# A change to a kernel

A Trainium2 kernel in Tile for eight cores. Each change is traced through the code before it is run; then its result is given, and at the end why.

## The inputs

From the reference program:

~~~python
D_MODEL = 1024
BATCH = 1
SEQ = 1024
DEPTH = 2
N_META = 16
CHUNK = 64
N_PAD = (-N_META) % CHUNK
DN_HEADS = 4
DN_HEAD_DIM = 128
DN_WIDTH = DN_HEADS * DN_HEAD_DIM
SC_GROUPS = 4
SC_WIDTH = D_MODEL - DN_WIDTH
MIX_WIDTH = DN_WIDTH + SC_WIDTH
DN_CONV = 3
SC_CONV = 3
D_FF = ((-(-8 * D_MODEL // 3) + 255) // 256) * 256
RMS_EPS = 1e-6
L2_EPS = 1e-6
IN_SIZES = (3 * DN_WIDTH, DN_WIDTH, 2 * DN_HEADS, 2 * DN_HEADS, SC_WIDTH, SC_WIDTH, SC_WIDTH)
IN_WIDTH = 4 * DN_WIDTH + 4 * DN_HEADS + 3 * SC_WIDTH
kernel_name = "hymba_gdn_shortconv_encoder"
_drawn_inputs = setup_float32
def setup_float32(seed: int = 0) -> dict:
    key = jax.random.key(0)
    ks = jax.random.split(key, 16)
    f32 = jnp.float32
    x = jax.random.normal(ks[0], (BATCH, SEQ, D_MODEL), f32)
    meta_tokens = jax.random.normal(ks[1], (N_META, D_MODEL), f32)
    norm1_w = 1.0 + 0.01 * jax.random.normal(ks[2], (DEPTH, D_MODEL), f32)
    w_in = jax.random.normal(ks[3], (DEPTH, D_MODEL, IN_WIDTH), f32) * D_MODEL ** -0.5
    conv_qkv_w = jax.random.normal(ks[4], (DEPTH, DN_CONV, 3 * DN_WIDTH), f32) * DN_CONV ** -0.5
    a_log = jnp.log(jax.random.uniform(ks[5], (DEPTH, 2, DN_HEADS), f32, minval=1.0, maxval=16.0))
    dt = jnp.exp(jax.random.uniform(ks[6], (DEPTH, 2, DN_HEADS), f32,
                                    minval=math.log(1e-3), maxval=math.log(1e-1)))
    dt_bias = dt + jnp.log(-jnp.expm1(-dt))
    dn_norm_w = 1.0 + 0.01 * jax.random.normal(ks[7], (DEPTH, DN_HEAD_DIM), f32)
    sc_conv_w = jax.random.normal(ks[8], (DEPTH, SC_CONV, SC_WIDTH), f32) * SC_CONV ** -0.5
    w_out = jax.random.normal(ks[9], (DEPTH, MIX_WIDTH, D_MODEL), f32) * MIX_WIDTH ** -0.5
    norm2_w = 1.0 + 0.01 * jax.random.normal(ks[10], (DEPTH, D_MODEL), f32)
    w_gate_up = jax.random.normal(ks[11], (DEPTH, D_MODEL, 2 * D_FF), f32) * D_MODEL ** -0.5
    w_down = jax.random.normal(ks[12], (DEPTH, D_FF, D_MODEL), f32) * D_FF ** -0.5
    final_norm_w = 1.0 + 0.01 * jax.random.normal(ks[13], (D_MODEL,), f32)
    return {"x": x, "meta_tokens": meta_tokens, "norm1_w": norm1_w, "w_in": w_in,
            "conv_qkv_w": conv_qkv_w, "a_log": a_log, "dt_bias": dt_bias,
            "dn_norm_w": dn_norm_w, "sc_conv_w": sc_conv_w, "w_out": w_out,
            "norm2_w": norm2_w, "w_gate_up": w_gate_up, "w_down": w_down,
            "final_norm_w": final_norm_w}
def setup_float32(seed=0):
    import zlib
    import numpy as np
    out = dict(_drawn_inputs(seed))
    spreads = {}
    factors = {'meta_tokens': 2.865,
     'norm1_w': 3.116,
     'dn_norm_w': 8.0,
     'norm2_w': 6.153,
     'final_norm_w': 5.486}
    for name, (base, spread) in spreads.items():
        noise = np.random.default_rng([zlib.crc32(name.encode()), seed]).standard_normal(out[name].shape)
        drawn = base * np.exp(spread * noise) if base else spread * noise
        out[name] = __import__('jax').numpy.asarray(drawn.astype(out[name].dtype))
    for name, factor in factors.items():
        out[name] = (out[name] * factor).astype(out[name].dtype)
    return out
def setup_inputs():
    return {k: jnp.asarray(v).astype(jnp.bfloat16) for k, v in setup_float32(0).items()}
~~~

## The kernel

This version passes the check below.

~~~python
import contextlib
import ml_dtypes
import numpy as np
import concourse.bass as bass
from concourse import mybir
ACT = mybir.ActivationFunctionType
ALU = mybir.AluOpType
BF = mybir.dt.bfloat16
F32 = mybir.dt.float32
ALLC = ("core_a", "core_b", "hbm")
GROUPS = [list(range(8))]
NT = 130
NO = 132
NB = 10
DQ = 4
DFF = 2816
EPS = 1e-6
def input_shard_spec():
    return {"x": (None, ALLC, None), "meta_tokens": (ALLC, None)}
def _tables():
    P, F = np.meshgrid(np.arange(128), np.arange(128), indexing="ij")
    core = np.zeros((8, 128, 268), np.float32)
    for r in range(8):
        isb = r >= 4
        core[r, :, 0:128] = (P >= F) if isb else (P <= F)
        core[r, :, 128:256] = (F <= P) if isb else (F >= P)
        core[r, :, 256] = 0.0 if isb else 1.0
        core[r, :, 257] = 1.0 if isb else 0.0
        core[r, :, 258:267] = 1
        core[r, 16:, 266] = 0
    fixed = np.zeros((128, 704), np.float32)
    fixed[:, 0:128] = P == F
    fixed[:, 128:256] = F > P
    for lv in range(7):
        b = 1 << lv
        m = -(((P // b) % 2 == 1) & (F // b == P // b - 1)).astype(np.float32) + (P == F)
        cols = [c for c in range(128) if (c // b) % 2 == 0]
        fixed[:, 256 + lv * 64:320 + lv * 64] = m[:, cols]
    return core, fixed.astype(ml_dtypes.bfloat16)
def kernel(tc, ins, outs):
    nc = tc.nc
    with contextlib.ExitStack() as es:
        _body(tc, nc, nc.vector, nc.scalar, nc.gpsimd, nc.tensor, ins, outs, es)
def _body(tc, nc, V, S, G, T, ins, outs, es):
    cp = es.enter_context(tc.sbuf_pool(name="cp", bufs=1))
    wp = es.enter_context(tc.sbuf_pool(name="wp", bufs=NB))
    sp = es.enter_context(tc.sbuf_pool(name="sp", bufs=2))
    pp = es.enter_context(tc.psum_pool(name="pp", bufs=5))
    pf = es.enter_context(tc.psum_pool(name="pf", bufs=3))
    pid = nc.partition_id()
    head = pid % 4
    isb_r = pid // 4
    core_n, fixed_n = _tables()
    def ps(shape, dt=F32):
        return pp.tile(shape, dt, name="ps", tag="ps")
    def pfl(shape, dt=F32):
        return pf.tile(shape, dt, name="pf", tag="pf")
    def ct(shape, dt, name, tag=None):
        return cp.tile(shape, dt, name=name, tag=tag or name)
    def order(later, earlier):
        tc.add_manual_dep(later.ins, earlier.ins.name,
                          mybir.DependencyInfo(mybir.DependencyClass.NoSync, mybir.DependencyReason.DATA),
                          reason="engine order")
    xt = ct([128, 1024], BF, "xt")
    ident_t = ct([128, 128], BF, "ident")
    fixed = ct([128, 576], BF, "fixed")
    core = ct([128, 268], F32, "core")
    mt = ct([2, 1024], BF, "mt")
    nrow = ct([16, 128], BF, "nrow")
    prow = ct([68, 128], BF, "prow")
    adt = ct([128, 2, 2], BF, "adt")
    ident_d = nc.inline_tensor(fixed_n[:, 0:128].copy(), name="ident_t")
    fixed_d = nc.inline_tensor(fixed_n[:, 128:].copy(), name="fixed_t")
    core_d = nc.inline_tensor(core_n, name="core_t")
    wba = [ct([128, 8, 16], BF, f"wba{l}") for l in range(2)]
    def load_wba(eng, l):
        eng.dma_start(out=wba[l][:], in_=ins["w_in"][l][:, 2048:2064].rearrange("(k p) c -> p k c", p=128))
    nc.sync.dma_start(out=ident_t[:], in_=ident_d[:, :])
    nc.sync.dma_start(out=xt[:], in_=ins["x"][0])
    nc.sync.dma_start(out=mt[:], in_=ins["meta_tokens"][:, :])
    nc.sync.dma_start(out=nrow[:], in_=ins["norm1_w"].rearrange("l (k p) -> (l k) p", p=128))
    load_wba(nc.sync, 0)
    nc.gpsimd.dma_start(out=core[:], in_=core_d[bass.ds(pid, 1)].rearrange("o p f -> p (o f)"))
    for j, nm in enumerate(("a_log", "dt_bias")):
        nc.gpsimd.dma_start(out=adt[:, j], in_=ins[nm].rearrange("l a b -> l (a b)").unsqueeze(0)[:, :, bass.ds(pid, 1)].rearrange("o l e -> o (l e)").broadcast_to([128, 2]))
    nc.gpsimd.dma_start(out=prow[50:68].unsqueeze(1), in_=ins["conv_qkv_w"].rearrange("l k (t h p) -> (l k t) h p", t=3, h=4)[:, bass.ds(head, 1)])
    nc.gpsimd.dma_start(out=prow[26:50], in_=ins["sc_conv_w"].rearrange("l k (t p) -> (l k t) p", p=128))
    nc.gpsimd.dma_start(out=prow[0:16], in_=ins["norm2_w"].rearrange("l (k p) -> (l k) p", p=128))
    nc.gpsimd.dma_start(out=prow[16:24], in_=ins["final_norm_w"].rearrange("(k p) -> k p", p=128))
    nc.gpsimd.dma_start(out=prow[24:26], in_=ins["dn_norm_w"][:, :])
    nc.scalar.dma_start(out=fixed[:], in_=fixed_d[:, :])
    load_wba(nc.gpsimd, 1)
    ident = ident_t[:]
    up = fixed[:, 0:128]
    lev = fixed[:, 128:576].rearrange("p (v c) -> p v c", v=7)
    tri = core[:, 0:128]
    minc = core[:, 128:256]
    isF = core[:, 256:257]
    isB = core[:, 257:258]
    valid = core[:, 258:267]
    wq_dma = []
    gates = []
    def wdma(out, in_):
        i = nc.sync.dma_start(out=out, in_=in_)
        if gates:
            tc.add_manual_dep(i.ins, gates.pop().ins.name,
                              mybir.DependencyInfo(mybir.DependencyClass.Sync, mybir.DependencyReason.DATA), reason="exchange first")
        if len(wq_dma) >= DQ:
            tc.add_manual_dep(i.ins, wq_dma[-DQ].ins.name,
                              mybir.DependencyInfo(mybir.DependencyClass.Sync, mybir.DependencyReason.DATA), reason="queue depth")
        wq_dma.append(i)
    def load_cols(src, c0, n):
        t = wp.tile([128, 4096], BF, name="w", tag="w")
        v = t[:, 0:8 * n].rearrange("p (k c) -> p k c", c=n)
        sv = src[:, c0:c0 + n].rearrange("(k p) c -> p k c", p=128)
        for q in range(4):
            wdma(v[:, q * 2:q * 2 + 2], sv[:, q * 2:q * 2 + 2])
        return v
    def load_rows(src, r0, nk):
        t = wp.tile([128, 4096], BF, name="w", tag="w")
        v = t[:, 0:nk * 1024].rearrange("p (k c) -> p k c", c=1024)
        sv = src[r0:r0 + nk * 128, :].rearrange("(k p) c -> p k c", p=128)
        for q in range(nk):
            wdma(v[:, q], sv[:, q])
        return v
    ones_c = ct([128, 128], BF, "ones_c")
    V.memset(ones_c[:], 1.0)
    ones_m = ct([128, 1], BF, "ones_m")
    V.memset(ones_m[:], 1.0 / 1024)
    ones_v = ct([128, 1], BF, "ones_v")
    V.memset(ones_v[:], 1.0 / 128)
    ones_f = ct([128, 128], F32, "ones_f")
    V.memset(ones_f[:], 1.0)
    zeros = ct([128, 128], BF, "zeros")
    V.memset(zeros[:], 0.0)
    nx = ct([128, 2], F32, "nx")
    V.memset(nx[:], 1.0)
    ox = ct([128, 8], F32, "ox")
    V.memset(ox[:], 1.0)
    p1 = ct([128, 7, 9, 128], BF, "p1")
    qkvc = ct([128, 3, 9, 128], BF, "qkvc")
    rg = ct([128, 9, 2], F32, "rg")
    rgx = rg[:, 0:8]
    ob = ct([128, 8, NO], BF, "ob")
    mbk = ct([128, 18], BF, "mbk")
    mb = ct([128, 2, 18], BF, "mb")
    first = ct([128, 4, 17], BF, "first")
    last = ct([128, 4, 17], BF, "last")
    for t in (mbk, mb, first, last):
        V.memset(t[:], 0.0)
    G.memset(rg[:, 8], 0.0)
    G.memset(qkvc[:, :, 8], 0.0)
    G.memset(ob[:], 0.0)
    identf = ct([128, 128], F32, "identf")
    V.tensor_copy(identf[:], ident)
    identh = ct([128, 128], F32, "identh")
    V.tensor_scalar(identh[:], ident, 1.0 / 16, None, ALU.mult)
    h = ct([128, 8, NT], F32, "h")
    hw = ct([128, 8, NT], BF, "hw")
    xn = ct([128, 8, NT], BF, "xn")
    sq = ct([128, 8, NT], BF, "sq")
    pn = ct([128, 16], F32, "pn")
    pc = ct([128, 68], F32, "pc")
    n1w = [pn[:, l * 8:l * 8 + 8] for l in range(2)]
    n2w = [pc[:, l * 8:8 + l * 8] for l in range(2)]
    fnw = pc[:, 16:24]
    dnw = [pc[:, 24 + l:25 + l] for l in range(2)]
    scw = [pc[:, 26 + l * 12:38 + l * 12] for l in range(2)]
    cw = [pc[:, 50 + l * 9:59 + l * 9] for l in range(2)]
    def prep(m0, n, w, N, eng=V):
        S.activation(sq[:, m0:m0 + n, 0:N], h[:, m0:m0 + n, 0:N], ACT.Square)
        i = eng.tensor_tensor(hw[:, m0:m0 + n, 0:N], h[:, m0:m0 + n, 0:N], w[:, m0:m0 + n].unsqueeze(2).broadcast_to([128, n, N]), ALU.mult)
        return i
    eA = ct([128, 2], F32, "eA")
    i_eA = S.activation(eA[:], adt[:, 0], ACT.Exp)
    dtb = ct([128, 2], F32, "dtb")
    V.tensor_copy(dtb[:], adt[:, 1])
    negA = ct([128, 2, 9], F32, "negA")
    for l in range(2):
        V.tensor_scalar(negA[:, l], valid, eA[:, l:l + 1], -1.0, ALU.mult, ALU.mult)
    p = ps([128, 16])
    T.matmul(p[:], lhsT=nrow[:], rhs=ident[0:16, 0:16], start=True, stop=True)
    V.tensor_copy(pn[:], p[:])
    p = ps([128, 8, 2])
    for k in range(8):
        T.matmul(p[:, k], lhsT=mt[:, k * 128:(k + 1) * 128], rhs=ident[0:2, 0:2], start=True, stop=True)
    V.tensor_copy(h[:, :, 128:130], p[:])
    def warm(n, after=None):
        p = pfl([128, 4, 128])
        for _ in range(n):
            i = T.matmul(p[:], lhsT=zeros[:], rhs=zeros[:].unsqueeze(1).broadcast_to([128, 4, 128]), start=True, stop=True)
            if after is not None:
                order(i, after)
    warm(4)
    for k4 in range(2):
        p = ps([128, 4, 128])
        for k in range(4):
            T.matmul(p[:, k], lhsT=xt[:, (k4 * 4 + k) * 128:(k4 * 4 + k + 1) * 128], rhs=ident, start=True, stop=True)
        V.tensor_copy(h[:, k4 * 4:k4 * 4 + 4, 0:128], p[:])
        i_hw = prep(k4 * 4, 4, n1w[0], NT)
    def seed(x, shape, name):
        yi = sp.tile(shape, mybir.dt.int32, name=name + "i", tag=name + "i")
        V.tensor_scalar(yi[:], x.bitcast(mybir.dt.int32), -0.5, float(0x5F3759DF), ALU.mult, ALU.add)
        return yi[:].bitcast(F32)
    def rsqrt_small(x, shape, name):
        y = seed(x, shape, name)
        for it in range(2):
            t = sp.tile(shape, F32, name=name + "t", tag=name + "t")
            V.scalar_tensor_tensor(t[:], y, -0.5, y, ALU.mult, ALU.mult)
            V.tensor_tensor(t[:], t[:], x, ALU.mult)
            yn = sp.tile(shape, F32, name=name + "y", tag=name + "y")
            V.scalar_tensor_tensor(yn[:], t[:], 1.5, y, ALU.add, ALU.mult)
            y = yn[:]
        return y
    def rsqrt_cols(cols, name):
        ys = [seed(x, [x.shape[0], 1], f"{name}{j}") for j, x in enumerate(cols)]
        for c in (3.0, 12.0):
            ts = []
            for j, x in enumerate(cols):
                t = sp.tile([x.shape[0], 1], F32, name=f"{name}t{j}", tag=f"{name}t{j}")
                V.tensor_scalar(t[:], ys[j], x, ys[j], ALU.mult, ALU.mult)
                ts.append(t)
            for j, x in enumerate(cols):
                yn = sp.tile([x.shape[0], 1], F32, name=f"{name}y{j}", tag=f"{name}y{j}")
                V.scalar_tensor_tensor(yn[:], ts[j][:], -c, ys[j], ALU.add, ALU.mult)
                ys[j] = yn[:]
        return ys
    def stats(N):
        p = ps([128, 2])
        for k in range(8):
            T.matmul(p[:, 0:1], lhsT=sq[:, k, 0:128], rhs=ones_m[:], start=(k == 0), stop=(k == 7))
        if N == NT:
            for k in range(8):
                T.matmul(p[0:2, 1:2], lhsT=sq[:, k, 128:130], rhs=ones_m[:], start=(k == 0), stop=(k == 7))
        V.tensor_scalar(nx[:, 0:1], p[:, 0:1], EPS, None, ALU.add)
        cols = [nx[:, 0:1]]
        if N == NT:
            V.tensor_scalar(nx[0:2, 1:2], p[0:2, 1:2], EPS, None, ALU.add)
            cols.append(nx[0:2, 1:2])
        return rsqrt_cols(cols, "n")
    def replicate(ys, N):
        p = ps([128, NT])
        T.matmul(p[:, 0:128], lhsT=ys[0].broadcast_to([128, 128]), rhs=identh[:], start=True, stop=True)
        if N == NT:
            T.matmul(p[:, 128:130], lhsT=ys[1].broadcast_to([2, 128]), rhs=identh[0:2, 0:2], start=True, stop=True)
        r = sp.tile([128, NT], F32, name="rep", tag="rep")
        V.tensor_copy(r[:, 0:N], p[:, 0:N])
        return r
    def make_xn(rep, N):
        V.tensor_tensor(xn[:, :, 0:N], hw[:, :, 0:N], rep[:, 0:N].unsqueeze(1).broadcast_to([128, 8, N]), ALU.mult)
    last_silu = None
    i_exp = []
    pool_last = []
    def silu(out, in_):
        nonlocal last_silu
        i = S.activation(out, in_, ACT.Silu)
        for e in i_exp:
            order(i, e)
        last_silu = i
        return i
    def layer(l):
        nonlocal last_silu, i_exp
        N2 = NT if l == 0 else 128
        w_in = ins["w_in"][l]
        wq = [None] * 3
        for t in (1, 0, 2):
            wq[t] = load_cols(w_in, t * 512, 512)
        wsc = [None] * 3
        for i in (1, 2):
            wsc[i] = load_cols(w_in, 2064 + i * 512, 512)
        def sm(shape, name, dt=F32, tag=None):
            return sp.tile(shape, dt, name=name, tag=tag or name, bufs=1)
        if l == 0:
            p = ps([128, 68])
            T.matmul(p[:], lhsT=prow[:], rhs=ident[0:68, 0:68], start=True, stop=True)
            V.tensor_copy(pc[:], p[:])
        dg = sm([128, 9, 128], "dg", BF)
        i_dg = G.tensor_tensor(dg[:], ident.unsqueeze(1).broadcast_to([128, 9, 128]), cw[l].unsqueeze(2).broadcast_to([128, 9, 128]), ALU.mult)
        dsp = sm([128, 1], "dsp")
        i_sp = S.activation(dsp[:], ones_f[:, 0:1], ACT.Softplus)
        order(i_sp, i_eA if last_silu is None else last_silu)
        rbk = sm([128, 8, NT], "rbk", BF, "osum")
        rb = sm([128, 8, 2, NT], "rb", BF)
        block1 = contextlib.ExitStack()
        cc = block1.enter_context(tc.collective(replica_groups=GROUPS, shared_outs=[rg[:], rbk[:], rb[:]], sems=3))
        y = stats(NT)
        p = ps([128, 2, 16])
        for k in range(8):
            T.matmul(p[:, 0], lhsT=hw[:, k, 0:128], rhs=wba[l][:, k], start=(k == 0), stop=(k == 7))
        for k in range(8):
            T.matmul(p[0:2, 1], lhsT=hw[:, k, 128:130], rhs=wba[l][:, k], start=(k == 0), stop=(k == 7))
        gsx = sp.tile([128, 8, 2], F32, name="gsx", tag="gsx")
        V.tensor_scalar(gsx[:], p[:, 0].rearrange("p (t j) -> p j t", t=2), y[0], 1.0 / 16, ALU.mult, ALU.mult)
        gsm = sp.tile([2, 8, 2], F32, name="gsm", tag="gsm")
        V.tensor_scalar(gsm[:], p[0:2, 1].rearrange("p (t j) -> p j t", t=2), y[1], 1.0 / 16, ALU.mult, ALU.mult)
        inc = cc.remote_dma_broadcast_einops(rgx, gsx[:], remote_sem=cc.sems[0], rearrange="R p S f -> S p R f")
        inc += cc.remote_dma_broadcast_einops(rg[0:16, 8], gsm[:], remote_sem=cc.sems[0], rearrange="R p S f -> S (R p) f")
        cc.wait_inc(cc.sems[0], inc, acquire=[rg[:]])
        xk = sm([128, 8, NT], "xk", BF)
        xqv = sm([128, 8, 2, NT], "xs", BF)
        rep = None
        for h0 in (0, 2):
            p = ps([128, 2, NT])
            for i in range(2):
                for k in range(8):
                    T.matmul(p[:, i], lhsT=wq[1][:, k, (h0 + i) * 128:(h0 + i + 1) * 128], rhs=hw[:, k, :], start=(k == 0), stop=(k == 7))
            if h0 == 0:
                rep = replicate(y, NT)
            V.tensor_tensor(xk[:, h0:h0 + 2], p[:], rep[:].unsqueeze(1).broadcast_to([128, 2, NT]), ALU.mult)
            S.activation(xk[:, h0 + 4:h0 + 6], xk[:, h0:h0 + 2], ACT.Copy)
        inc = cc.remote_dma_broadcast_einops(rbk[:], xk[:], remote_sem=cc.sems[1], rearrange="R p S f -> S p R f")
        cc.wait_inc(cc.sems[1], inc, acquire=[rbk[:]])
        evac, acopy = [], []
        for hd in range(4):
            p = ps([128, 2, NT])
            for i, t in enumerate((0, 2)):
                for k in range(8):
                    T.matmul(p[:, i], lhsT=wq[t][:, k, hd * 128:(hd + 1) * 128], rhs=hw[:, k, :], start=(k == 0), stop=(k == 7))
            evac.append(V.tensor_tensor(xqv[:, hd], p[:], rep[:].unsqueeze(1).broadcast_to([128, 2, NT]), ALU.mult))
            acopy.append(S.activation(xqv[:, hd + 4], xqv[:, hd], ACT.Copy))
        inc = cc.remote_dma_broadcast_einops(
            rb[:].rearrange("p r t f -> p r (t f)"), xqv[:].rearrange("p r t f -> p r (t f)"),
            remote_sem=cc.sems[2], rearrange="R p S f -> S p R f")
        cc.wait_inc(cc.sems[2], inc, acquire=[rb[:]])
        block1.close()
        make_xn(rep, NT)
        spl = sm([128, 9], "spl")
        S.activation(spl[:], rg[:, :, 1], ACT.Softplus, bias=dtb[:, l:l + 1])
        eb = sm([128, 9], "eb")
        i_eb = S.activation(eb[:], rg[:, :, 0], ACT.Exp, scale=-1.0)
        for e in acopy:
            order(e, i_eb)
        g = sm([128, 9], "g")
        i_g = V.tensor_tensor(g[:], spl[:], negA[:, l], ALU.mult)
        for e in evac:
            order(e, i_g)
        beta = sm([128, 9], "beta")
        V.tensor_scalar(eb[:], eb[:], 1.0, None, ALU.add)
        V.reciprocal(beta[:], eb[:])
        pg = ps([128, 2, 9])
        T.matmul(pg[:, 0], lhsT=tri, rhs=g[:], start=True, stop=True)
        T.matmul(pg[:, 1], lhsT=ones_f[:], rhs=g[:], start=True, stop=True)
        Gc = sm([128, 2, 9], "Gc")
        V.tensor_copy(Gc[:], pg[:])
        eG = sm([128, 2, 9], "eG")
        S.activation(eG[:], Gc[:], ACT.Exp)
        gl = eG[:, 1]
        ekd = sm([128, 9], "ekd")
        V.tensor_tensor(ekd[:], Gc[:, 1], Gc[:, 0], ALU.subtract)
        S.activation(ekd[:], ekd[:], ACT.Exp)
        D = sm([128, 9, 128], "D", BF)
        eGr = sm([128, 9, 128], "eGr", BF)
        Dm = sm([128, 9, 128], "Dm", BF)
        Du = sm([128, 9, 128], "Du", BF)
        XQ = sm([128, 2, 9, 128], "XQ", BF)
        i_exp = []
        for c0, n in ((0, 4), (4, 4), (8, 1)):
            p = ps([128, n, 128])
            for i in range(n):
                c = c0 + i
                i_dec = T.matmul(p[:, i], lhsT=g[:, c:c + 1].broadcast_to([128, 128]), rhs=tri, start=True, stop=True)
            df = sp.tile([128, 4, 128], F32, name="df", tag="df")
            V.tensor_tensor(df[:, 0:n], p[:], Gc[:, 0, c0:c0 + n].unsqueeze(2).broadcast_to([128, n, 128]), ALU.subtract)
            V.scalar_tensor_tensor(df[:, 0:n], df[:, 0:n], -1.0, df[:, 0:n], ALU.mult, ALU.min)
            i_exp.append(S.activation(D[:, c0:c0 + n], df[:, 0:n], ACT.Exp))
            i_exp.append(S.activation(eGr[:, c0:c0 + n], p[:], ACT.Exp))
            V.tensor_tensor(Du[:, c0:c0 + n], D[:, c0:c0 + n], up.unsqueeze(1).broadcast_to([128, n, 128]), ALU.mult)
        G.tensor_tensor(Dm[:], D[:], minc.unsqueeze(1).broadcast_to([128, 9, 128]), ALU.mult)
        i_xq = G.tensor_tensor(XQ[:, 0], ident.unsqueeze(1).broadcast_to([128, 9, 128]), gl.unsqueeze(2).broadcast_to([128, 9, 128]), ALU.mult)
        dmy = sm([128, 1], "dmy")
        silu(dmy[:], ones_f[:, 0:1])
        edge = sp.tile([128, 16], BF, name="edge", tag="edge")
        eall = sp.tile([128, 8, 16], BF, name="eall", tag="eall")
        pcs = sm([128, 4, 134], "pcs", BF)
        cs = sm([128, 4, NT], "cs", BF)
        bs = sm([128, 4, NT], "bs", BF)
        zs = sm([128, 4, NT], "zs", BF)
        mix = sm([128, 8, NT], "mix", BF)
        MG = ((0, 3), (3, 3), (6, 2))
        def proj1(p, i, w, o):
            for k in range(8):
                mm = T.matmul(p[:, i], lhsT=w[:, k, o * 128:(o + 1) * 128], rhs=xn[:, k, :], start=(k == 0), stop=(k == 7))
                if k == 0:
                    order(mm, i_dec)
        def out_proj(w, ks, m0, n, pool):
            p = pool([128, n, NT])
            for i in range(n):
                for k in ks:
                    T.matmul(p[:, i, 0:N2], lhsT=w[:, k % 4, (m0 + i) * 128:(m0 + i + 1) * 128], rhs=mix[:, k, 0:N2], start=(k == ks[0]), stop=(k == ks[-1]))
            V.tensor_tensor(h[:, m0:m0 + n, 0:N2], h[:, m0:m0 + n, 0:N2], p[:, :, 0:N2], ALU.add)
        for i0 in (0, 2):
            p = pfl([128, 2, NT])
            for i in range(2):
                proj1(p, i, wsc[1], i0 + i)
            order(S.activation(cs[:, i0:i0 + 2], p[:], ACT.Copy), i_eb)
            p = pfl([128, 2, NT])
            for i in range(2):
                proj1(p, i, wsc[2], i0 + i)
            i_p = V.tensor_tensor(pcs[:, i0:i0 + 2, 5:133], cs[:, i0:i0 + 2, 0:128], p[:, :, 0:128], ALU.mult)
            V.tensor_tensor(pcs[:, i0:i0 + 2, 1:3], cs[:, i0:i0 + 2, 128:130], p[:, :, 128:130], ALU.mult)
        ev = edge[:].rearrange("p (t e) -> p t e", e=4)
        V.tensor_copy(ev[:, :, 0:2], pcs[:, :, 1:9].rearrange("p t (a b) -> p t a b", b=4)[:, :, :, 0])
        V.tensor_copy(ev[:, :, 2:3], pcs[:, :, 2:3])
        V.tensor_copy(ev[:, :, 3:4], pcs[:, :, 132:133])
        oall = sm([128, 8, NO], "oall", BF)
        block2 = contextlib.ExitStack()
        cc2 = block2.enter_context(tc.collective(replica_groups=GROUPS, shared_outs=[eall[:], oall[:]], sems=2))
        inc = cc2.remote_dma_broadcast_einops(eall[:], edge[:], remote_sem=cc2.sems[0], repeat="R p f -> S p R f")
        cc2.wait_inc(cc2.sems[0], inc, acquire=[eall[:]])
        def halo():
            er = eall[:].rearrange("p r (t k a) -> p k t a r", t=4, k=2)
            V.tensor_copy(first[:, :, 0:16].rearrange("p t (a r) -> p t a r", a=2), er[:, 0])
            V.tensor_copy(last[:, :, 1:17].rearrange("p t (a r) -> p t a r", a=2), er[:, 1])
            lv_ = last[:, :, 0:16].rearrange("p t (a r) -> p t a r", a=2)
            rv_ = first[:, :, 1:17].rearrange("p t (a r) -> p t a r", a=2)
            V.tensor_copy(pcs[:, :, 0:8].rearrange("p t (a b) -> p t a b", b=4)[:, :, :, 0:1], lv_[:, :, :, bass.ds(pid, 1)])
            for a, col in ((0, 3), (1, 133)):
                V.tensor_copy(pcs[:, :, col:col + 1], rv_[:, :, a, bass.ds(pid, 1)])
        fill = []
        box = {}
        def f_b(i0, i):
            if i == 0:
                box["p"] = pfl([128, 2, NT])
            proj1(box["p"], i, wsc[0], i0 + i)
            if i == 1:
                S.activation(bs[:, i0:i0 + 2], box["p"][:], ACT.Copy)
        def f_z(i0, i):
            if i == 0:
                box["p"] = pfl([128, 2, NT])
            proj1(box["p"], i, wz, i0 + i)
            if i == 1:
                silu(zs[:, i0:i0 + 2], box["p"][:])
                if i0 == 2:
                    V.tensor_scalar(zs[:], zs[:], dnw[l], None, ALU.mult)
        def f_sc(i0):
            p = pfl([128, 2, 132])
            for i in range(2):
                for kk in range(3):
                    T.matmul(p[:, i], lhsT=dgs[:, kk * 4 + i0 + i], rhs=pcs[:, i0 + i, kk:kk + 132], start=(kk == 0), stop=(kk == 2))
            V.tensor_tensor(mix[:, 4 + i0:6 + i0, 0:128], p[:, :, 4:132], bs[:, i0:i0 + 2, 0:128], ALU.mult)
            V.tensor_tensor(mix[:, 4 + i0:6 + i0, 128:130], p[:, :, 0:2], bs[:, i0:i0 + 2, 128:130], ALU.mult)
        for i0 in (0, 2):
            for i in range(2):
                fill.append(lambda i0=i0, i=i: f_b(i0, i))
        fill.append(halo)
        for i0 in (0, 2):
            fill.append(lambda i0=i0: f_sc(i0))
        def filler(cnt=1):
            for _ in range(cnt):
                if fill:
                    fill.pop(0)()
        V.tensor_copy(mbk[:, 1:17].rearrange("p (r two) -> p r two", two=2), rbk[:, :, 128:130])
        gates.append(V.tensor_copy(mbk[:, 17:18], rbk[:, 0, 0:1]))
        def recv_qv():
            for t in range(2):
                V.tensor_copy(mb[:, t, 1:17].rearrange("p (r two) -> p r two", two=2), rb[:, :, t, 128:130])
            V.tensor_copy(mb[:, :, 17:18], rb[:, 0, :, 0:1])
        def conv_meta_k():
            p = ps([128, 16])
            for kk in (1, 0, 2):
                T.matmul(p[:], lhsT=dg[:, kk * 3 + 1], rhs=mbk[:, kk:kk + 16], start=(kk == 1), stop=(kk == 2))
            silu(qkvc[:, 1, 8, 0:16], p[:])
        def conv_meta_qv():
            p = ps([128, 2, 16])
            for i, t in enumerate((0, 2)):
                for kk in (1, 0, 2):
                    T.matmul(p[:, i], lhsT=dg[:, kk * 3 + t], rhs=mb[:, i, kk:kk + 16], start=(kk == 1), stop=(kk == 2))
            for i, t in enumerate((0, 2)):
                silu(qkvc[:, t, 8, 0:16], p[:, i])
        def conv(c0, t):
            src = rbk[:] if t == 1 else rb[:, :, t // 2]
            p = pfl([128, 4, 128])
            T.matmul(p[:], lhsT=dg[:, 3 + t], rhs=src[:, c0:c0 + 4, 0:128], start=True, stop=False)
            T.matmul(p[:, :, 1:128], lhsT=dg[:, t], rhs=src[:, c0:c0 + 4, 0:127], start=False, stop=False)
            if c0 == 0:
                T.matmul(p[:, 0, 0:1], lhsT=dg[:, t], rhs=src[:, 7, 129:130], start=False, stop=False)
                T.matmul(p[:, 1:4, 0:1], lhsT=dg[:, t], rhs=src[:, 0:3, 127:128], start=False, stop=False)
            else:
                T.matmul(p[:, :, 0:1], lhsT=dg[:, t], rhs=src[:, c0 - 1:c0 + 3, 127:128], start=False, stop=False)
            n = 4 if c0 == 0 else 3
            T.matmul(p[:, 0:n, 127:128], lhsT=dg[:, 6 + t], rhs=src[:, c0 + 1:c0 + 1 + n, 0:1], start=False, stop=False)
            T.matmul(p[:, :, 0:127], lhsT=dg[:, 6 + t], rhs=src[:, c0:c0 + 4, 1:128], start=False, stop=True)
            silu(qkvc[:, t, c0:c0 + 4], p[:])
        if l == 0:
            G.tensor_copy(p1[:, 0:4].rearrange("p a b f -> p (a b) f"), ident.unsqueeze(1).broadcast_to([128, 36, 128]))
            order(V.tensor_copy(p1[:, 4:7].rearrange("p a b f -> p (a b) f"), ident.unsqueeze(1).broadcast_to([128, 27, 128])), i_g)
        dgs = sm([128, 12, 128], "dgs", BF)
        i_dgs = G.tensor_tensor(dgs[:], ident.unsqueeze(1).broadcast_to([128, 12, 128]), scw[l].unsqueeze(2).broadcast_to([128, 12, 128]), ALU.mult)
        if pool_last:
            order(i_dgs, pool_last[0])
            order(i_dg, pool_last[0])
        sqk = sm([128, 2, 9, 128], "sqk", BF)
        ssx = sm([128, 2, 9], "ssx")
        br = sm([128, 9], "br")
        inV = sm([128, 9], "inV")
        inK = sm([128, 9], "inK")
        cU = sm([128, 9], "cU")
        osc = sm([128, 9, 2], "osc")
        t9 = sm([128, 9], "t9")
        def ssk(c0, n):
            r = slice(c0, c0 + n)
            V.tensor_tensor(sqk[:, 1, r], qkvc[:, 1, r], qkvc[:, 1, r], ALU.mult)
            p = ps([128, n])
            for i in range(n):
                T.matmul(p[:, i:i + 1], lhsT=sqk[:, 1, c0 + i], rhs=ones_c[:, 0:1], start=True, stop=True)
            V.tensor_scalar(ssx[:, 1, r], p[:], EPS, None, ALU.add)
            V.reciprocal(cU[:, r], ssx[:, 1, r])
            V.tensor_tensor(cU[:, r], cU[:, r], beta[:, r], ALU.mult)
        def kscal1():
            V.tensor_scalar(inK[:], cU[:], isB, isF, ALU.mult, ALU.add)
            V.tensor_tensor(inK[:], inK[:], eG[:, 0], ALU.mult)
            V.tensor_scalar(osc[:, :, 0], cU[:], isF, isB, ALU.mult, ALU.add)
            V.tensor_scalar(osc[:, :, 1], osc[:, :, 0], -1.0, None, ALU.mult)
        def kscal2():
            rk = rsqrt_small(ssx[:, 1], [128, 9], "k9")
            V.tensor_tensor(br[:], beta[:], rk, ALU.mult)
            V.tensor_tensor(t9[:], ssx[:, 1], rk, ALU.mult)
            V.tensor_scalar(t9[:], t9[:], isF, None, ALU.mult)
            V.scalar_tensor_tensor(inV[:], br[:], isB, t9[:], ALU.mult, ALU.add)
        U = sm([128, 9, 128], "U", BF)
        DA = sm([128, 2, 9, 128], "DA", BF)
        VK = sm([128, 2, 9, 128], "VK", BF)
        def gram_k(c0, n):
            p = ps([128, n, 128])
            for i in range(n):
                T.matmul(p[:, i], lhsT=qkvc[:, 1, c0 + i], rhs=qkvc[:, 1, c0 + i], start=True, stop=True)
            for i in range(n):
                c = c0 + i
                V.scalar_tensor_tensor(U[:, c], p[:, i], cU[:, c:c + 1], Du[:, c], ALU.mult, ALU.mult)
        ktok = sm([128, 9, 128], "ktok", BF)
        vtok = sm([128, 9, 128], "vtok", BF)
        def bc(x, c0, n):
            return x[:, c0:c0 + n].unsqueeze(2).broadcast_to([128, n, 128])
        def tok(t, dst, c0, n):
            p = pfl([128, n, 128])
            for i in range(n):
                T.matmul(p[:, i], lhsT=qkvc[:, t, c0 + i], rhs=ident, start=True, stop=True)
            S.activation(dst[:, c0:c0 + n], p[:], ACT.Copy)
        def tok_k(c0, n):
            tok(1, ktok, c0, n)
            r = slice(c0, c0 + n)
            G.tensor_tensor(DA[:, 0, r], ktok[:, r], bc(ekd, c0, n), ALU.mult)
            G.tensor_tensor(VK[:, 1, r], ktok[:, r], bc(inK, c0, n), ALU.mult)
        def tok_v(c0, n):
            tok(2, vtok, c0, n)
            r = slice(c0, c0 + n)
            G.tensor_tensor(VK[:, 0, r], vtok[:, r], bc(inV, c0, n), ALU.mult)
        def q_side(c0, n):
            r = slice(c0, c0 + n)
            G.tensor_tensor(XQ[:, 1, r], qkvc[:, 0, r], eGr[:, r], ALU.mult)
            V.tensor_tensor(sqk[:, 0, r], qkvc[:, 0, r], qkvc[:, 0, r], ALU.mult)
        def ssq():
            p = pfl([128, 2, 8])
            for c in range(8):
                T.matmul(p[:, 0, c:c + 1], lhsT=sqk[:, 0, c], rhs=ones_c[:, 0:1], start=True, stop=True)
            if l == 0:
                for r in range(8):
                    T.matmul(p[0:2, 1, r:r + 1], lhsT=sqk[:, 0, 8, 2 * r:2 * r + 2], rhs=ones_c[:, 0:1], start=True, stop=True)
            V.tensor_scalar(ob[:, :, 130], p[:, 0], EPS, 128.0 * EPS, ALU.add, ALU.mult)
            if l == 0:
                V.tensor_scalar(ob[0:2, :, 131], p[0:2, 1], EPS, 128.0 * EPS, ALU.add, ALU.mult)
        def gram_q(c0, n):
            p = pfl([128, n, 128])
            for i in range(n):
                T.matmul(p[:, i], lhsT=qkvc[:, 1, c0 + i], rhs=qkvc[:, 0, c0 + i], start=True, stop=True)
            V.tensor_tensor(DA[:, 1, c0:c0 + n], p[:], Dm[:, c0:c0 + n], ALU.mult)
        TC = sm([128, 2, 9, 128], "TC", BF)
        def inv_init(c0, n):
            i_tc = G.tensor_copy(TC[:].rearrange("p t n f -> p (t n) f"), ident.unsqueeze(1).broadcast_to([128, 2 * n, 128]))
            order(i_xq, i_tc)
            if pool_last:
                order(i_tc, pool_last[0])
        def blk(ap, b, odd):
            return ap.rearrange("p (n two b) -> p n two b", two=2, b=b)[:, :, odd]
        def blkn(ap, b, odd):
            return ap.rearrange("p n (m two b) -> p n m two b", two=2, b=b)[:, :, :, odd]
        def inv_a(c0, n, lv):
            b = 1 << lv
            p = ps([128, n, 64])
            pv = p[:].rearrange("p n (m b) -> p n m b", b=b)
            T.matmul(pv, lhsT=ident, rhs=blk(ident, b, 0).unsqueeze(1).broadcast_to([128, n, 64 // b, b]), start=True, stop=False)
            for i in range(n):
                T.matmul(p[:, i], lhsT=U[:, c0 + i], rhs=blk(TC[:, 1, c0 + i], b, 0), start=False, stop=(i == n - 1))
            V.tensor_tensor(blkn(p1[:, lv, c0:c0 + n], b, 0), pv,
                            lev[:, lv].rearrange("p (m b) -> p m b", b=b).unsqueeze(1).broadcast_to([128, n, 64 // b, b]), ALU.mult)
        def inv_b(c0, n, lv, dve):
            b = 1 << lv
            cs_ = slice(c0, c0 + n)
            P = p1[:, lv]
            pa = ps([128, n, 64])
            pb = ps([128, n, 64])
            for i in range(n):
                T.matmul(pa[:, i], lhsT=TC[:, 0, c0 + i], rhs=blk(P[:, c0 + i], b, 0), start=True, stop=True)
            for i in range(n):
                T.matmul(pb[:, i], lhsT=P[:, c0 + i], rhs=blk(TC[:, 0, c0 + i], b, 1), start=True, stop=True)
            S.activation(blkn(TC[:, 1, cs_], b, 0), pa[:].rearrange("p n (m b) -> p n m b", b=b), ACT.Copy)
            V.tensor_copy(blkn(TC[:, 0, cs_], b, 1), pb[:].rearrange("p n (m b) -> p n m b", b=b))
        inv_init(0, 9)
        conv(0, 1)
        conv(4, 1)
        conv_meta_k()
        ssk(0, 4)
        gram_k(0, 4)
        ssk(4, 5)
        gram_k(4, 4)
        gram_k(8, 1)
        kscal1()
        recv_qv()
        wsc[0] = load_cols(w_in, 2064, 512)
        wz = load_cols(w_in, 1536, 512)
        wo = [load_rows(ins["w_out"][l], i * 512, 4) for i in (1, 0)][::-1]
        extra = {0: [lambda: tok_k(0, 4), lambda: conv(0, 0)],
                 1: [lambda: (tok_k(4, 4), tok_k(8, 1)), lambda: conv(4, 0), conv_meta_qv],
                 2: [lambda: conv(0, 2), lambda: q_side(0, 4)],
                 3: [lambda: conv(4, 2), lambda: q_side(4, 5), kscal2],
                 4: [lambda: gram_q(0, 4), lambda: tok_v(0, 4)],
                 5: [lambda: gram_q(4, 4), lambda: tok_v(4, 4), lambda: tok_v(8, 1)],
                 6: [lambda: gram_q(8, 1), ssq]}
        for lv in range(7):
            m = 5 if lv < 4 else 4
            inv_a(0, 4, lv)
            filler()
            inv_a(4, m, lv)
            inv_b(0, 4, lv, False)
            ex = extra[lv]
            ex[0]()
            inv_b(4, m, lv, True)
            for f in ex[1:]:
                f()
            filler()
        filler(100)
        UW = sm([128, 2, 9, 128], "UW", BF, "rb")
        Bm = sm([128, 9, 128], "Bm", F32, "sqk")
        def fin1(c0, n, dve):
            p = ps([128, n, 2, 128])
            for i in range(n):
                T.matmul(p[:, i], lhsT=TC[:, bass.ds(isb_r, 1), c0 + i].rearrange("p o f -> p (o f)"), rhs=VK[:, :, c0 + i], start=True, stop=True)
            if dve:
                V.tensor_tensor(UW[:, :, c0:c0 + n].rearrange("p t n f -> p n t f"), p[:], osc[:, c0:c0 + n].unsqueeze(3).broadcast_to([128, n, 2, 128]), ALU.mult)
            else:
                for i in range(n):
                    for j in (1, 0):
                        S.activation(UW[:, j, c0 + i], p[:, i, j], ACT.Copy, scale=osc[:, c0 + i, j:j + 1])
        f2 = []
        def fin2(c0, n):
            pa = ps([128, n, 128])
            pb = ps([128, n, 128])
            for i in range(n):
                T.matmul(pa[:, i], lhsT=UW[:, 1, c0 + i], rhs=DA[:, 0, c0 + i], start=True, stop=True)
            for i in range(n):
                f2.append(T.matmul(pb[:, i], lhsT=DA[:, 0, c0 + i], rhs=UW[:, 0, c0 + i], start=True, stop=True))
            V.tensor_tensor(XQ[:, 0, c0:c0 + n], XQ[:, 0, c0:c0 + n], pa[:], ALU.add)
            S.activation(Bm[:, c0:c0 + n], pb[:], ACT.Copy)
        def fin3(c0, n):
            p = pfl([128, n, 128])
            for i in range(n):
                order(T.matmul(p[:, i], lhsT=ident, rhs=XQ[:, 1, c0 + i], start=True, stop=False), f2[-1])
                T.matmul(p[:, i], lhsT=UW[:, 1, c0 + i], rhs=DA[:, 1, c0 + i], start=False, stop=True)
            S.activation(XQ[:, 1, c0:c0 + n], p[:], ACT.Copy)
        fin1(8, 1, False)
        fin1(0, 2, True)
        fin1(6, 2, False)
        fin2(8, 1)
        fin1(2, 2, True)
        fin2(0, 2)
        fin1(4, 2, True)
        fin2(6, 2)
        fin2(2, 2)
        fin2(4, 2)
        fin3(0, 4)
        fin3(4, 4)
        if l == 0:
            fin3(8, 1)
        def dyn(ap, idx):
            return ap[:, bass.ds(idx, 1)]
        Sa = sm([128, 9, 128], "Sa", BF, "Du")
        V.tensor_scalar(Sa[:, 0], Bm[:, 8], isF, None, ALU.mult)
        def o_u(n):
            ph = n + isb_r * (7 - 2 * n)
            po = pfl([128, 128])
            T.matmul(po[:], lhsT=dyn(UW[:, 0], ph).rearrange("p o f -> p (o f)"), rhs=dyn(DA[:, 1], ph).rearrange("p o f -> p (o f)"), start=True, stop=False)
            return po
        def o_out(n):
            ph = n + isb_r * (7 - 2 * n)
            po = o_u(n)
            T.matmul(po[:], lhsT=Sa[:, n], rhs=dyn(XQ[:, 1], ph).rearrange("p o f -> p (o f)"), start=False, stop=True)
            S.activation(dyn(ob, ph)[:, :, 0:128], po[:].unsqueeze(1), ACT.Copy)
        obox = {}
        def of(m, half):
            if half == 0:
                obox["p"] = ps([128, NT])
            p = obox["p"]
            for k in (4, 5) if half == 0 else (6, 7):
                T.matmul(p[:, 0:N2], lhsT=wo[1][:, k % 4, m * 128:(m + 1) * 128], rhs=mix[:, k, 0:N2], start=(k == 4), stop=(k == 7))
            if half == 1:
                V.tensor_tensor(h[:, m, 0:N2], h[:, m, 0:N2], p[:, 0:N2], ALU.add)
        for n in range(8):
            ph = n + isb_r * (7 - 2 * n)
            p = ps([128, 128])
            i_c = T.matmul(p[:], lhsT=dyn(XQ[:, 0], ph).rearrange("p o f -> p (o f)"), rhs=Sa[:, n], start=True, stop=True)
            V.tensor_tensor(Sa[:, n + 1], p[:], dyn(Bm, ph).rearrange("p o f -> p (o f)"), ALU.add)
            of(n, 0)
            of(n, 1)
            if n >= 1:
                o_out(n - 1)
        o_out(7)
        if l == 0:
            p = ps([128, 16])
            T.matmul(p[:], lhsT=UW[:, 0, 8], rhs=DA[:, 1, 8, 0:16], start=True, stop=True)
            om = sm([128, 16], "om")
            V.tensor_copy(om[:], p[:])
            p = ps([128, 16])
            T.matmul(p[:], lhsT=Sa[:, 8], rhs=XQ[:, 1, 8, 0:16], start=True, stop=True)
            V.scalar_tensor_tensor(ob[:, :, 128:130], p[:].rearrange("p (r two) -> p r two", two=2), isB,
                                   om[:].rearrange("p (r two) -> p r two", two=2), ALU.mult, ALU.add)
        inc = cc2.remote_dma_broadcast_einops(oall[:], ob[:], remote_sem=cc2.sems[1], rearrange="R p S f -> S p R f")
        cc2.wait_inc(cc2.sems[1], inc, acquire=[oall[:]])
        block2.close()
        for i0 in (0, 2):
            for i in range(2):
                f_z(i0, i)
        warm(8)
        osum = sm([128, 4, NT], "osum")
        osq = sm([128, 4, NT], "osq", BF)
        p = ps([128, 8])
        for i0 in (0, 2):
            r = slice(i0, i0 + 2)
            i_os = V.tensor_tensor(osum[:, r, 0:N2], oall[:, r, 0:N2], oall[:, 4 + i0:6 + i0, 0:N2], ALU.add)
            S.activation(osq[:, r, 0:N2], osum[:, r, 0:N2], ACT.Square)
            for hd in (i0, i0 + 1):
                i_ss = T.matmul(p[:, hd:hd + 1], lhsT=osq[:, hd, 0:128], rhs=ones_v[:], start=True, stop=True)
                if l == 0:
                    T.matmul(p[0:2, 4 + hd:5 + hd], lhsT=osq[:, hd, 128:130], rhs=ones_v[:], start=True, stop=True)
        V.tensor_tensor(ox[:, 0:4], p[:, 0:4], oall[:, 0:4, 130], ALU.add)
        if l == 0:
            V.tensor_tensor(ox[0:2, 4:8], p[0:2, 4:8], oall[0:2, 0:4, 131], ALU.add)
        warm(4, i_ss)
        yo = rsqrt_small(ox[:], [128, 8], "o")
        yob = sm([128, 8], "yob", BF)
        V.tensor_copy(yob[:], yo)
        for i0 in (0, 2):
            r = slice(i0, i0 + 2)
            V.tensor_tensor(osum[:, r, 0:N2], osum[:, r, 0:N2], zs[:, r, 0:N2], ALU.mult)
        for i0 in (0, 2):
            p = ps([128, 2, NT])
            for i in range(2):
                hd = i0 + i
                T.matmul(p[:, i, 0:128], lhsT=yob[:, hd:hd + 1].broadcast_to([128, 128]), rhs=ident, start=True, stop=True)
                if l == 0:
                    T.matmul(p[:, i, 128:130], lhsT=yob[0:2, 4 + hd:5 + hd].broadcast_to([2, 128]), rhs=ident[0:2, 0:2], start=True, stop=True)
            V.tensor_tensor(mix[:, i0:i0 + 2, 0:N2], osum[:, i0:i0 + 2, 0:N2], p[:, :, 0:N2], ALU.mult)
        pool_last.clear()
        for m0 in (0, 2, 4, 6):
            out_proj(wo[0], (0, 1, 2, 3), m0, 2, ps)
            i = prep(m0, 2, n2w[l], N2, G if m0 in (0, 4) else V)
            if m0 == 4:
                pool_last.append(i)
        wgu = ins["w_gate_up"][l]
        act = sp.tile([128, 22, NT], BF, name="act", tag="xs", bufs=1)
        blk_g = blk_u = None
        for i0 in range(0, 22, 2):
            if i0 % 4 == 0:
                n = min(512, DFF - i0 * 128)
                blk_g = load_cols(wgu, i0 * 128, n)
                blk_u = load_cols(wgu, DFF + i0 * 128, n)
            if i0 == 0:
                y = stats(N2)
            if i0 == 4:
                make_xn(rep, N2)
            src = hw if i0 < 4 else xn
            pg_ = ps([128, 2, NT])
            pu_ = ps([128, 2, NT])
            for w, p in ((blk_g, pg_), (blk_u, pu_)):
                for i in range(2):
                    o = (i0 % 4 + i) * 128
                    for k in range(8):
                        T.matmul(p[:, i, 0:N2], lhsT=w[:, k, o:o + 128], rhs=src[:, k, 0:N2], start=(k == 0), stop=(k == 7))
            sg = sp.tile([128, 2, NT], BF, name="sg", tag="sg")
            if i0 == 0:
                rep = replicate(y, N2)
            if i0 < 4:
                rb2 = rep[:, 0:N2].unsqueeze(1).broadcast_to([128, 2, N2])
                gt = sp.tile([128, 2, NT], F32, name="gt", tag="gt")
                V.tensor_tensor(gt[:, :, 0:N2], pg_[:, :, 0:N2], rb2, ALU.mult)
                silu(sg[:, :, 0:N2], gt[:, :, 0:N2])
                ut = sp.tile([128, 2, NT], F32, name="ut", tag="ut")
                V.tensor_tensor(ut[:, :, 0:N2], pu_[:, :, 0:N2], rb2, ALU.mult)
                V.tensor_tensor(act[:, i0:i0 + 2, 0:N2], sg[:, :, 0:N2], ut[:, :, 0:N2], ALU.mult)
            else:
                silu(sg[:, :, 0:N2], pg_[:, :, 0:N2])
                V.tensor_tensor(act[:, i0:i0 + 2, 0:N2], sg[:, :, 0:N2], pu_[:, :, 0:N2], ALU.mult)
        wd = [load_rows(ins["w_down"][l], i * 512, 4 if i < 5 else 2) for i in range(6)]
        nw = n1w[1] if l == 0 else fnw
        for m0, n in MG:
            p = ps([128, n, NT])
            for i in range(n):
                for k in range(22):
                    T.matmul(p[:, i, 0:N2], lhsT=wd[k // 4][:, k % 4, (m0 + i) * 128:(m0 + i + 1) * 128], rhs=act[:, k, 0:N2], start=(k == 0), stop=(k == 21))
            V.tensor_tensor(h[:, m0:m0 + n, 0:N2], h[:, m0:m0 + n, 0:N2], p[:, :, 0:N2], ALU.add)
            prep(m0, n, nw, N2)
    layer(0)
    layer(1)
    y = stats(128)
    ot = ct([128, 1024], BF, "ot", "xt")
    for k4 in range(2):
        p = ps([128, 4, 128])
        for k in range(4):
            T.matmul(p[:, k], lhsT=hw[:, k4 * 4 + k, 0:128], rhs=ident, start=True, stop=True)
        V.tensor_scalar(ot[:, k4 * 512:(k4 + 1) * 512], p[:].rearrange("p k f -> p (k f)"), y[0], 1.0 / 16, ALU.mult, ALU.mult)
    og = ct([128, 8, 1024], BF, "og", "p1")
    with tc.collective(replica_groups=GROUPS, shared_outs=[og[:]], sems=1) as cc:
        (sem,) = cc.sems
        inc = cc.remote_dma_broadcast_einops(og[:], ot[:], remote_sem=sem, repeat="R p f -> S p R f")
        cc.wait_inc(sem, inc, acquire=[og[:]])
    nc.sync.dma_start(out=outs[0][0].rearrange("(r p) f -> p r f", p=128), in_=og[:])
~~~

## The check

Each version is built for the chip and then run in the instruction-level simulator with its race detector on. The run must end, and the outputs must be finite and agree with the reference within bounds. A version can fail by a data race, a semaphore race, a deadlock, NaN or inf, wrong values, a read of memory that it has not written, or a refusal by the build. The simulator fills memory that was never written with NaN and refuses most reads of bytes that still belong to an earlier tile. Tile gives a tile its slot at its first write; tiles of one tag take their slots in the order in which the code first writes them, while other ready work may be reordered; a deadlock over slots is found when the kernel is built.

## Change 1, to the kernel above

~~~diff
--- before.py
+++ after.py
@@ -202,16 +202,22 @@
         yi = sp.tile(shape, mybir.dt.int32, name=name + "i", tag=name + "i")
         V.tensor_scalar(yi[:], x.bitcast(mybir.dt.int32), -0.5, float(0x5F3759DF), ALU.mult, ALU.add)
         return yi[:].bitcast(F32)
-    def rsqrt_small(x, shape, name):
+    def rsqrt_step(x, shape, name, out=None):
         y = seed(x, shape, name)
-        for it in range(2):
-            t = sp.tile(shape, F32, name=name + "t", tag=name + "t")
-            V.scalar_tensor_tensor(t[:], y, -0.5, y, ALU.mult, ALU.mult)
-            V.tensor_tensor(t[:], t[:], x, ALU.mult)
-            yn = sp.tile(shape, F32, name=name + "y", tag=name + "y")
-            V.scalar_tensor_tensor(yn[:], t[:], 1.5, y, ALU.add, ALU.mult)
-            y = yn[:]
-        return y
+        t = sp.tile(shape, F32, name=name + "t", tag=name + "t")
+        V.tensor_tensor(t[:], y, y, ALU.mult)
+        w = sp.tile(shape, F32, name=name + "w", tag=name + "w")
+        V.tensor_tensor(w[:], t[:], x, ALU.mult)
+        ys = sp.tile(shape, F32, name=name + "s", tag=name + "s")
+        V.tensor_scalar(ys[:], y, -5.0 / 16, None, ALU.mult)
+        q = sp.tile(shape, F32, name=name + "q", tag=name + "q")
+        V.scalar_tensor_tensor(q[:], w[:], -21.0 / 5, w[:], ALU.add, ALU.mult)
+        q2 = sp.tile(shape, F32, name=name + "r", tag=name + "r")
+        V.scalar_tensor_tensor(q2[:], q[:], 7.0, w[:], ALU.add, ALU.mult)
+        if out is None:
+            out = sp.tile(shape, F32, name=name + "y", tag=name + "y")[:]
+        V.scalar_tensor_tensor(out, q2[:], -7.0, ys[:], ALU.add, ALU.mult)
+        return out
     def rsqrt_cols(cols, name):
         ys = [seed(x, [x.shape[0], 1], f"{name}{j}") for j, x in enumerate(cols)]
         for c in (3.0, 12.0):
@@ -442,9 +448,6 @@
         for i0 in (0, 2):
             for i in range(2):
                 fill.append(lambda i0=i0, i=i: f_b(i0, i))
-        fill.append(halo)
-        for i0 in (0, 2):
-            fill.append(lambda i0=i0: f_sc(i0))
         def filler(cnt=1):
             for _ in range(cnt):
                 if fill:
@@ -499,7 +502,9 @@
         t9 = sm([128, 9], "t9")
         def ssk(c0, n):
             r = slice(c0, c0 + n)
-            V.tensor_tensor(sqk[:, 1, r], qkvc[:, 1, r], qkvc[:, 1, r], ALU.mult)
+            i_sk = V.tensor_tensor(sqk[:, 1, r], qkvc[:, 1, r], qkvc[:, 1, r], ALU.mult)
+            if box.get("U"):
+                order(i_sk, box["U"])
             p = ps([128, n])
             for i in range(n):
                 T.matmul(p[:, i:i + 1], lhsT=sqk[:, 1, c0 + i], rhs=ones_c[:, 0:1], start=True, stop=True)
@@ -512,7 +517,7 @@
             V.tensor_scalar(osc[:, :, 0], cU[:], isF, isB, ALU.mult, ALU.add)
             V.tensor_scalar(osc[:, :, 1], osc[:, :, 0], -1.0, None, ALU.mult)
         def kscal2():
-            rk = rsqrt_small(ssx[:, 1], [128, 9], "k9")
+            rk = rsqrt_step(ssx[:, 1], [128, 9], "k9")
             V.tensor_tensor(br[:], beta[:], rk, ALU.mult)
             V.tensor_tensor(t9[:], ssx[:, 1], rk, ALU.mult)
             V.tensor_scalar(t9[:], t9[:], isF, None, ALU.mult)
@@ -526,7 +531,7 @@
                 T.matmul(p[:, i], lhsT=qkvc[:, 1, c0 + i], rhs=qkvc[:, 1, c0 + i], start=True, stop=True)
             for i in range(n):
                 c = c0 + i
-                V.scalar_tensor_tensor(U[:, c], p[:, i], cU[:, c:c + 1], Du[:, c], ALU.mult, ALU.mult)
+                box["U"] = V.scalar_tensor_tensor(U[:, c], p[:, i], cU[:, c:c + 1], Du[:, c], ALU.mult, ALU.mult)
         ktok = sm([128, 9, 128], "ktok", BF)
         vtok = sm([128, 9, 128], "vtok", BF)
         def bc(x, c0, n):
@@ -539,7 +544,7 @@
         def tok_k(c0, n):
             tok(1, ktok, c0, n)
             r = slice(c0, c0 + n)
-            G.tensor_tensor(DA[:, 0, r], ktok[:, r], bc(ekd, c0, n), ALU.mult)
+            order(G.tensor_tensor(DA[:, 0, r], ktok[:, r], bc(ekd, c0, n), ALU.mult), cc2.triggers[0])
             G.tensor_tensor(VK[:, 1, r], ktok[:, r], bc(inK, c0, n), ALU.mult)
         def tok_v(c0, n):
             tok(2, vtok, c0, n)
@@ -547,7 +552,7 @@
             G.tensor_tensor(VK[:, 0, r], vtok[:, r], bc(inV, c0, n), ALU.mult)
         def q_side(c0, n):
             r = slice(c0, c0 + n)
-            G.tensor_tensor(XQ[:, 1, r], qkvc[:, 0, r], eGr[:, r], ALU.mult)
+            order(G.tensor_tensor(XQ[:, 1, r], qkvc[:, 0, r], eGr[:, r], ALU.mult), cc2.triggers[0])
             V.tensor_tensor(sqk[:, 0, r], qkvc[:, 0, r], qkvc[:, 0, r], ALU.mult)
         def ssq():
             p = pfl([128, 2, 8])
@@ -594,7 +599,11 @@
             for i in range(n):
                 T.matmul(pb[:, i], lhsT=P[:, c0 + i], rhs=blk(TC[:, 0, c0 + i], b, 1), start=True, stop=True)
             S.activation(blkn(TC[:, 1, cs_], b, 0), pa[:].rearrange("p n (m b) -> p n m b", b=b), ACT.Copy)
-            V.tensor_copy(blkn(TC[:, 0, cs_], b, 1), pb[:].rearrange("p n (m b) -> p n m b", b=b))
+            pbv = pb[:].rearrange("p n (m b) -> p n m b", b=b)
+            if dve:
+                V.tensor_copy(blkn(TC[:, 0, cs_], b, 1), pbv)
+            else:
+                S.activation(blkn(TC[:, 0, cs_], b, 1), pbv, ACT.Copy)
         inv_init(0, 9)
         conv(0, 1)
         conv(4, 1)
@@ -604,16 +613,15 @@
         ssk(4, 5)
         gram_k(4, 4)
         gram_k(8, 1)
-        kscal1()
         recv_qv()
         wsc[0] = load_cols(w_in, 2064, 512)
         wz = load_cols(w_in, 1536, 512)
         wo = [load_rows(ins["w_out"][l], i * 512, 4) for i in (1, 0)][::-1]
-        extra = {0: [lambda: tok_k(0, 4), lambda: conv(0, 0)],
+        extra = {0: [lambda: tok_k(0, 4), lambda: conv(0, 0), kscal1],
                  1: [lambda: (tok_k(4, 4), tok_k(8, 1)), lambda: conv(4, 0), conv_meta_qv],
                  2: [lambda: conv(0, 2), lambda: q_side(0, 4)],
                  3: [lambda: conv(4, 2), lambda: q_side(4, 5), kscal2],
-                 4: [lambda: gram_q(0, 4), lambda: tok_v(0, 4)],
+                 4: [lambda: gram_q(0, 4), lambda: tok_v(0, 4), halo],
                  5: [lambda: gram_q(4, 4), lambda: tok_v(4, 4), lambda: tok_v(8, 1)],
                  6: [lambda: gram_q(8, 1), ssq]}
         for lv in range(7):
@@ -621,14 +629,12 @@
             inv_a(0, 4, lv)
             filler()
             inv_a(4, m, lv)
-            inv_b(0, 4, lv, False)
+            inv_b(0, 4, lv, lv < 3)
             ex = extra[lv]
             ex[0]()
             inv_b(4, m, lv, True)
             for f in ex[1:]:
                 f()
-            filler()
-        filler(100)
         UW = sm([128, 2, 9, 128], "UW", BF, "rb")
         Bm = sm([128, 9, 128], "Bm", F32, "sqk")
         def fin1(c0, n, dve):
@@ -660,9 +666,11 @@
         fin1(8, 1, False)
         fin1(0, 2, True)
         fin1(6, 2, False)
+        f_sc(0)
         fin2(8, 1)
         fin1(2, 2, True)
         fin2(0, 2)
+        f_sc(2)
         fin1(4, 2, True)
         fin2(6, 2)
         fin2(2, 2)
@@ -735,9 +743,8 @@
         if l == 0:
             V.tensor_tensor(ox[0:2, 4:8], p[0:2, 4:8], oall[0:2, 0:4, 131], ALU.add)
         warm(4, i_ss)
-        yo = rsqrt_small(ox[:], [128, 8], "o")
         yob = sm([128, 8], "yob", BF)
-        V.tensor_copy(yob[:], yo)
+        rsqrt_step(ox[:], [128, 8], "o", yob[:])
         for i0 in (0, 2):
             r = slice(i0, i0 + 2)
             V.tensor_tensor(osum[:, r, 0:N2], osum[:, r, 0:N2], zs[:, r, 0:N2], ALU.mult)
~~~

### Trace

1. Hunks in order.
 - `rsqrt_step` replaces `rsqrt_small`: one polynomial step, new `sp` tags ending in w, s, q, r, optional `out`.
 - `fill` loses `halo` and both `f_sc`.
 - `ssk` orders its square after `box["U"]`; `gram_k` sets `box["U"]`.
 - `kscal2` calls `rsqrt_step`.
 - `tok_k` and `q_side` order a Pool product after `cc2.triggers[0]`.
 - `inv_b` sends the `pb` evacuation to ScalarE when `dve` is false; the call passes `lv < 3`.
 - `kscal1()` leaves the straight line and joins the end of `extra[0]`; `halo` joins `extra[4]`.
 - The second `filler()` per level and `filler(100)` go; `f_sc(0)` and `f_sc(2)` sit among the `fin` calls.
 - `yob` is written directly by `rsqrt_step`.

2. Is the polynomial right? With w = x·y², q = w² − 4.2w, q2 = w³ − 4.2w² + 7w, and the result is (q2 − 7)(−5y/16) = y(35 − 35w + 21w² − 5w³)/16. That equals y(1 + e/2 + 3e²/8 + 5e³/16) for e = 1 − w. A seed error near 3.4% gives e near 0.07 and a remainder near 35/128·e⁴, about 7e-6. The values are sound. The bf16 `yob[:]` is an SBUF VectorE output, as the removed copy's output was, and it is an SBUF tile of the same [128, 8] shape.

3. Do the new tags fit? Tiles rounded to 32 bytes give `cp` 46720, `wp` 10 × 8192 = 81920, and `sp` about 81952 (12224 double-buffered plus 69728 single). The sum is 210592 bytes. The growth is 8 × 64 for `k9` w, s, q, r (36 bytes padded to 64, two buffers each), 8 × 32 for `o`, less 64 for the absent `oy`: 704. The new total is 211296. The Trainium skill's SBUF page leaves about 208 KiB usable, so it fits by about 1.5 KB.

4. Do the fillers still run? `fill` holds four `f_b` closures. Levels 0, 1, 2 and 3 each pop one, so `bs` is complete after level 3; levels 4 to 6 pop nothing. `halo` is traced at level 4 and both `f_sc` later, among the `fin` calls, so `pcs` columns 0, 4, 3 and 133 precede the shifted reads. `mix[:, 4:8]` is then written before `of` reads it. `f_sc` takes one 1056-byte PSUM tile (2 × 132 × 4) from tag `pf`, within a bank. This closes.

5. Can the `box["U"]` edge make a cycle? In `ssk(0, 4)` the key is absent in that layer's fresh `box`. `ssk(4, 5)` then follows the last `U` write of `gram_k(0, 4)`, which of `cU` reads only the first chunk's part. Both are on VectorE in program order already; no cycle.

6. Can the trigger edge stall Pool? `edge` depends on `pcs`, `cs`, `xn` and the loaded `wsc[1]`, `wsc[2]`, all traced earlier, and none depends on `DA` or `XQ[:, 1]`. The exchange is requested before `tok_k` is called. The lines of the collective that fill `triggers` are not printed, so nothing is held against it.

7. Does ScalarE writing `TC[:, 0]` break `inv_b`? `pa` matmuls read whole `TC[:, 0, c]` and `pb` matmuls read its odd blocks; both are traced before the write, so Tile orders it. At level 3, b = 8, the view is [128, 4, 8, 8] on both sides. `pa` and `pb` are separate tiles, thus separate banks, and the Trainium skill's PSUM page lets ScalarE read PSUM. It holds.

8. Who writes the scalars of `kscal1` before their readers? Writers: `V.tensor_scalar(inK[:], cU[:], isB, isF, ...)`, the in-place product with `eG`, and the two `osc` writes. Outside `kscal1`, `osc` is first read in `fin1`, after all levels, which is fine. `inK` is read in `tok_k`: `G.tensor_tensor(VK[:, 1, r], ktok[:, r], bc(inK, c0, n), ALU.mult)`.

9. Trace level 0 of layer 0. `inv_a(0, 4, 0)`, `filler()` which runs `f_b(0, 0)`, `inv_a(4, 5, 0)`, `inv_b(0, 4, 0, True)`. Then `ex[0]()` is `lambda: tok_k(0, 4)`: it reads `inK[:, 0:4]`. Next comes `inv_b(4, 5, 0, True)`. Only then does `for f in ex[1:]` run `conv(0, 0)` and after it `kscal1`, the first writer of `inK`.

10. Could a scheduler put `kscal1` first? Dependencies follow the order of tracing: the `tok_k(0, 4)` read has no earlier write to depend on, and the later write counts as a write after a read, so it waits for the Pool product. Reordering cannot supply the value. `inK` is one tile, `sm([128, 9], "inK")`, with no memset and no earlier write in layer 0; its slot comes only with the first write.

11. The other chunks: level 1 calls `tok_k(4, 4)` and `tok_k(8, 1)` after `kscal1`, so they are good. In layer 1 the tile is again new and `tok_k(0, 4)` again reads before its write; there the slot would hold layer 0's tile. The consequence in layer 0 flows on through `VK[:, 1, 0:4]` to `fin1`, `UW`, and the output as NaN, but the read itself comes earlier.

12. Weighing. Space, polynomial, fillers and the ScalarE evacuation close; the trigger list is unprinted. The `inK` read at level 0 precedes its only writer on every schedule, so the expected failure is a read of never-written memory, with NaN only as its sequel.

Verdict before the run: it reads memory that it has not written, or goes out of bounds (chance of passing: 3 in 100).

### Result

The version read memory that it had not written, or went out of bounds.

~~~text
concourse.bass_interp.WorkerFailure: Worker process crashed during simulation: 3 (exit code 1), 5 (exit code 1), 6 (exit code 1), 7 (exit code 1), 8 (exit code 1)
Worker 3 raised RuntimeError: Attempt to read data for sbuf tensor inK_604 (id: 95) accessed memory that's uninitialized
(The other workers' errors are in this exception's `raised`, and on stderr.)
~~~

## Trying a fix

Steps 9 and 10 found this fault. The message names `inK_604`, uninitialized, raised by worker 3; workers 3, 5, 6, 7 and 8 crashed and only worker 3's error is printed. The name matches `sm([128, 9], "inK")`, which `tok_k(0, 4)` reads before `kscal1` in `extra[0]`.

~~~diff
--- before.py
+++ after.py
@@ -618,5 +618,5 @@
         wz = load_cols(w_in, 1536, 512)
         wo = [load_rows(ins["w_out"][l], i * 512, 4) for i in (1, 0)][::-1]
-        extra = {0: [lambda: tok_k(0, 4), lambda: conv(0, 0), kscal1],
+        extra = {0: [lambda: (kscal1(), tok_k(0, 4)), lambda: conv(0, 0)],
                  1: [lambda: (tok_k(4, 4), tok_k(8, 1)), lambda: conv(4, 0), conv_meta_qv],
                  2: [lambda: conv(0, 2), lambda: q_side(0, 4)],
~~~

`kscal1` now writes all nine columns of `inK` inside level 0, before `tok_k(0, 4)` is traced, in both layers. Its inputs `cU` and `eG` are complete by then, and outside `kscal1` `osc` is read only in `fin1`. `inV` is written at level 3 and first read at level 4. No tile or count is added. What remains is a fault hidden so far, in the `triggers` edges or the moved `halo` and `f_sc`; both look ordered. Chance of passing: 90 in 100.

The patched version passed the check.

The run confirms that writing `inK` before `tok_k(0, 4)` cures the fault, and that nothing hidden behind it fails the check; the patched version was not run on a chip. It gives up only the placing of `kscal1` after `inv_b(4, m, lv, True)` and `conv(0, 0)`. It stays inside level 0. The old place, just before `recv_qv()`, would also do.

## Why change 1 failed

The rule comes from the code and the language's dependency tracking: a read waits only for writes traced before it, so a write traced later waits for the read instead. The kernel before the change was protected by calling `kscal1()` before the level loop. A chip (not run) would be harmed too: `VK[:, 1, 0:4]` would be scaled by whatever bytes lay there, and that product feeds `fin1` and `UW`.

The trace in hindsight. Steps 8 to 10 decided it: writer, reader, and the order of the level-0 calls.

Step 3 is false in its "12224 double-buffered", and so in the sums built on it, 81952, 210592 and 211296: each is 64 bytes too low. By the code, padded to 32 bytes, the double-buffered tags take 12288 bytes before the change and 12992 after it, a growth of 704 as the step says, so the totals are 210656 and 211360. Its finding that space suffices still holds, with about 1,500 bytes left of about 208 KiB.

Step 6 rested on left-out lines: what fills `triggers` is not printed. The patched version keeps those edges, so its check settles that they do not deadlock in the simulator. It settles the space doubt as well, since it builds with the same tiles.

To carry over. When a call that writes a tile is moved later, for example into a list of deferred closures, find the first read of what it writes and check that the writer is invoked before that read, in the order in which the code really makes the calls.
